# A change to a kernel

A Trainium2 kernel in raw Bass. Each change is traced through the code before it is run; then its result is given, and at the end why.

## The inputs

From the reference program:

~~~python
D_MODEL = 1024
BATCH = 1
SEQ = 512
DEPTH = 2
CHUNK = 64
LEFT_CHUNKS = 8
BAND = LEFT_CHUNKS + 1
N_HEADS = 16
HEAD_DIM = D_MODEL // N_HEADS
D_ATT = N_HEADS * HEAD_DIM
REL_CLIP = 128
N_REL = 2 * REL_CLIP + 1
D_RNN = ((4 * D_MODEL // 3 + 127) // 128) * 128
RNN_BLOCKS = 16
RNN_BLOCK_DIM = D_RNN // RNN_BLOCKS
CONV_WIDTH = 4
LRU_C = 8.0
D_FF = ((8 * D_MODEL // 3 + 127) // 128) * 128
EPS = 1e-6
IN_SPLITS = (D_RNN, 2 * D_RNN, 2 * D_RNN + D_ATT, 2 * D_RNN + 2 * D_ATT,
             2 * D_RNN + 3 * D_ATT, 2 * D_RNN + 3 * D_ATT + D_MODEL)
D_IN = 2 * D_RNN + 3 * D_ATT + 2 * D_MODEL
kernel_name = "hybrid_rglru_chunkattn_macaron"
_drawn_inputs = setup_inputs
def setup_inputs(seed: int = 0) -> dict:
    key = jax.random.key(seed)
    ks = jax.random.split(key, 32)
    nrm = lambda k, shape, scale: jax.random.normal(k, shape, jnp.float32) * scale
    gain = lambda k, shape: 1.0 + 0.02 * jax.random.normal(k, shape, jnp.float32)
    u = jax.random.uniform(ks[9], (DEPTH, D_RNN), jnp.float32, minval=0.9, maxval=0.999)
    a0 = u ** (1.0 / LRU_C)
    return {
        "x": nrm(ks[0], (BATCH, SEQ, D_MODEL), 1.0),
        "norm_ffn1": gain(ks[1], (DEPTH, D_MODEL)),
        "ffn1_w_gate": nrm(ks[2], (DEPTH, D_MODEL, D_FF), D_MODEL ** -0.5),
        "ffn1_w_up": nrm(ks[3], (DEPTH, D_MODEL, D_FF), D_MODEL ** -0.5),
        "ffn1_w_down": nrm(ks[4], (DEPTH, D_FF, D_MODEL), D_FF ** -0.5),
        "norm_mix": gain(ks[5], (DEPTH, D_MODEL)),
        "w_in": nrm(ks[6], (DEPTH, D_MODEL, D_IN), D_MODEL ** -0.5),
        "gate_bias": nrm(ks[7], (DEPTH, 2 * D_MODEL), 0.01),
        "conv_w": nrm(ks[8], (DEPTH, CONV_WIDTH, D_RNN), CONV_WIDTH ** -0.5),
        "conv_b": nrm(ks[10], (DEPTH, D_RNN), 0.01),
        "rg_w_a": nrm(ks[11], (DEPTH, RNN_BLOCKS, RNN_BLOCK_DIM, RNN_BLOCK_DIM), RNN_BLOCK_DIM ** -0.5),
        "rg_b_a": nrm(ks[12], (DEPTH, D_RNN), 0.01),
        "rg_w_x": nrm(ks[13], (DEPTH, RNN_BLOCKS, RNN_BLOCK_DIM, RNN_BLOCK_DIM), RNN_BLOCK_DIM ** -0.5),
        "rg_b_x": nrm(ks[14], (DEPTH, D_RNN), 0.01),
        "rg_lambda": jnp.log(a0) - jnp.log1p(-a0),
        "w_up_a": nrm(ks[15], (DEPTH, D_RNN, D_MODEL), D_RNN ** -0.5),
        "q_gain": gain(ks[16], (DEPTH, HEAD_DIM)),
        "k_gain": gain(ks[17], (DEPTH, HEAD_DIM)),
        "rel_table": nrm(ks[18], (DEPTH, N_HEADS, N_REL), 0.1),
        "w_up_b": nrm(ks[19], (DEPTH, D_ATT, D_MODEL), D_ATT ** -0.5),
        "w_out": nrm(ks[20], (DEPTH, D_MODEL, D_MODEL), D_MODEL ** -0.5),
        "norm_ffn2": gain(ks[21], (DEPTH, D_MODEL)),
        "ffn2_w_gate": nrm(ks[22], (DEPTH, D_MODEL, D_FF), D_MODEL ** -0.5),
        "ffn2_w_up": nrm(ks[23], (DEPTH, D_MODEL, D_FF), D_MODEL ** -0.5),
        "ffn2_w_down": nrm(ks[24], (DEPTH, D_FF, D_MODEL), D_FF ** -0.5),
    }
def setup_inputs(seed=0):
    import zlib
    import numpy as np
    out = dict(_drawn_inputs(seed))
    spreads = {}
    factors = {'norm_ffn1': 4.392,
     'norm_mix': 5.79,
     'gate_bias': 8.0,
     'rg_b_a': 23.293,
     'rg_b_x': 8.0,
     'q_gain': 8.0,
     'k_gain': 8.0,
     'rel_table': 7.362,
     'norm_ffn2': 4.984,
     'conv_b': 3.129}
    for name, (base, spread) in spreads.items():
        noise = np.random.default_rng([zlib.crc32(name.encode()), seed]).standard_normal(out[name].shape)
        drawn = base * np.exp(spread * noise) if base else spread * noise
        out[name] = __import__('jax').numpy.asarray(drawn.astype(out[name].dtype))
    for name, factor in factors.items():
        out[name] = (out[name] * factor).astype(out[name].dtype)
    return out
~~~

## The kernel

This version passes the check below. Parts that the changes do not touch are left out, as marked.

~~~python
from contextlib import ExitStack
import numpy as np
import concourse.bass as bass
from concourse import mybir
F32, F32R = mybir.dt.float32, mybir.dt.float32r
ACT, ALU = mybir.ActivationFunctionType, mybir.AluOpType
P = 128
D, S, DEPTH = 1024, 512, 2
HEADS, HD, CHUNK = 16, 64, 64
REL_CLIP, CONV, LRU_C, EPS = 128, 4, 8.0, 1e-6
RNN = ((4 * D // 3 + P - 1) // P) * P
RB = RNN // 16
FF = ((8 * D // 3 + P - 1) // P) * P
KD, KR, KF, KS = D // P, RNN // P, FF // P, S // P
PAIR = 2 * P
TURNS = FF // PAIR
SLOTS, AHEAD = 4, 3
IDLE_TURNS = (16, 4)
CW = 4 * PAIR
# ... lines 20 to 40 stand in the diff
G11B = [(0, 3), (3, 6), (6, 9), (9, 11)]
UP_A = [G11A, G11A, G11B, G11B]
XR_CHUNKS = (KR // 2) * len(G8) + 1
FFN_CHUNKS = TURNS * 4 + (KD // 2) * len(G22)
MIX_CHUNKS = 2 * XR_CHUNKS + RG_CHUNKS + sum(map(len, UP_A)) + 2 * KD + 2 * KD + KD + KD + KD
CHUNKS = 2 * FFN_CHUNKS + MIX_CHUNKS
BEFORE_ATTENTION = FFN_CHUNKS + MIX_CHUNKS - 3 * KD
PAR, NPAR = {}, 0
for _name, _n in (("ffn1_next", KD), ("mix", KD), ("ffn2", KD), ("gate", 2 * KD), ("conv_w", CONV * KR),
                  ("conv_b", KR), ("b_a", KR), ("b_x", KR), ("lam", KR), ("q_gain", 1), ("k_gain", 1)):
# ... lines 51 to 58 left out
TURNED = [(0, KS * P, (0,)), (KS * P, KS * P, (1, 3)), (2 * KS * P, 2 * P, (2,))]
# ... lines 60 to 64 left out
PER_TURN = {"hi_made": 4, "lo_made": 4, "chunk_begun": 4, "for_dve": 4, "silu_made": 2, "to_split": 2,
            "split_hi": 2, "split_lo": 2,
# ... lines 67 to 75 left out
class Counts:
    def __init__(self, sems, starts):
        self.names = {id(s): n for n, s in sems.items()}
        self.all = {n: Count(starts.get(n, 0)) for n in sems}
        self.open = {}
    def step(self, sem, by=1):
        self.all[self.names[id(sem)]].n += by
    def made(self, sem, by=1):
        self.step(sem, by)
        return by
    def now(self, sem, back=0):
        self.step(sem, -back)
        v = self.all[self.names[id(sem)]].value()
        self.step(sem, back)
        return v
    def next(self, sem, by=1):
        self.step(sem, by)
        return self.now(sem)
    def enter(self, kind, table, reg, first=0):
        self.open[kind] = (table, first, {n: c.n for n, c in self.all.items()})
        for n, c in self.all.items():
            c.loops[kind] = (reg, table.get(n, 0))
            c.n -= first * table.get(n, 0)
    def leave(self, kind, passes):
        table, first, before = self.open.pop(kind)
        for n, c in self.all.items():
            per = table.get(n, 0)
            made = c.n + first * per - before[n]
            assert made in (0, per), (kind, n, made, per)
            c.n = before[n] + made * (passes - first)
            del c.loops[kind]
def trunk(nc, x_in, w_gate1, w_up1, w_down1, w_in, rg_band, w_up_a, w_up_b, w_out, w_gate2, w_up2, w_down2,
# ... lines 108 to 111 left out
    with ctx:
        def sb(name, shape, dt=F32):
            return ctx.enter_context(nc.sbuf_tensor(name, shape, dt))
        def views(*parts):
            made = []
            with ExitStack() as scope:
                for n, (name, shape, dt) in enumerate(parts):
                    made.append(scope.enter_context(nc.sbuf_tensor(name, shape, dt)))
            return made
        def sem(name):
            return ctx.enter_context(nc.semaphore(name))
# ... lines 123 to 134 left out
        h_hi, h_lo = views(("h_hi", [P, KD, S], F32R), ("h_lo", [P, KD, S], F32R))
        y_tok, = views(("y_tok", [P, KS, D], F32))
        sb("h_and_y_tok", [P, 2, KD, S])
        raw = sb("raw", [P, SLOTS, CW])
        whi, wlo = sb("whi", [P, SLOTS, CW], F32R), sb("wlo", [P, SLOTS, CW], F32R)
        tmp = sb("tmp", [P, 2, S])
        square = sb("square", [P, 2, S])
        rstd = square[:, 0, :]
        rstd_mix = sb("rstd_mix", [P, S])
        square_hi, square_lo = sb("square_hi", [P, 2, S], F32R), sb("square_lo", [P, 2, S], F32R)
# ... lines 145 to 152 stand in the diff
        q, k, ya_out, gb_out, v, p0, p1, pt0, band2, pt1_tail = views(
            ("q", [P, KD, S], F32), ("k", [P, KD, S], F32), ("ya_out", [P, KD, S], F32), ("gb_out", [P, KD, S], F32),
            ("v", [P, KS, D], F32), ("p0", [P, TRI], F32), ("p1", [P, TRI], F32), ("pt0", [P, TRI], F32),
            ("band2", [P, S], F32), ("pt1_tail", [P, TRI - 2 * S], F32))
        o_hi, o_lo = views(("o_hi", [P, KD, S], F32R), ("o_lo", [P, KD, S], F32R))
        _, m_hi, m_lo = views(("pad_h", [P, 4 * N], F32), ("m_hi", [P, KD, S], F32R), ("m_lo", [P, KD, S], F32R))
        x_tok, _, rel_t = views(("x_tok", [P, KS, D], F32), ("pad_r", [P, 4 * N + KS * D + 3 * TRI - KS * D], F32),
                                ("rel_t", [DEPTH * HEADS, RELROW], F32))
        prob = [p0, p1]
        qk = [q, k]
        pt = [[pt0[:, at:at + width] for at, width, _ in TURNED],
              [square[:, 0, :], square[:, 1, :], pt1_tail[:, :]]]
        bias_of = [tmp[:, 0, :], tmp[:, 1, :], band2[:, :]]
        ps = ctx.enter_context(nc.psum_tensor("ps", [P, 8, S], F32))
        hi_made, lo_made, chunk_begun = sem("hi_made"), sem("lo_made"), sem("chunk_begun")
        raw_loaded = [sem(f"raw_loaded{s}") for s in range(SLOTS)]
        for_act, for_dve = sem("for_act"), sem("for_dve")
        bank_read = [sem(f"bank_read{b}") for b in range(8)]
        silu_made = sem("silu_made")
# ... lines 172 to 178 stand in the diff
        scan_step, soft_step = sem("scan_step"), sem("soft_step")
        lam_exp, decay_made = sem("lam_exp"), sem("decay_made")
        gelu_made, qk_made, qk_rstd = sem("gelu_made"), sem("qk_made"), sem("qk_rstd")
        scored, exp_made, inv_made = sem("scored"), sem("exp_made"), sem("inv_made")
        late_prob, early_prob = sem("late_prob"), sem("early_prob")
        turned, heads_out = [sem(f"turned{e}") for e in range(2)], sem("heads_out")
        gb_made, gb_act, ga_act = sem("gb_made"), sem("gb_act"), sem("ga_act")
        col_turned, xr_scaled = sem("col_turned"), sem("xr_scaled")
        band_masked = sem("band_masked")
        band_loaded = [sem(f"band_loaded{n}") for n in range(BANDS_HELD)]
        par_loaded = sem("par_loaded")
# ... lines 190 to 196 stand in the diff
            "diff_made": diff_made, "drive_made": drive_made, "scan_step": scan_step, "soft_step": soft_step,
            "lam_exp": lam_exp, "decay_made": decay_made, "gelu_made": gelu_made, "qk_made": qk_made,
            "qk_rstd": qk_rstd, "scored": scored, "exp_made": exp_made, "inv_made": inv_made,
            "late_prob": late_prob, "early_prob": early_prob, "heads_out": heads_out,
            "gb_made": gb_made, "gb_act": gb_act, "ga_act": ga_act, "col_turned": col_turned, "xr_scaled": xr_scaled,
            "band_masked": band_masked, "par_loaded": par_loaded,
            **{f"turned{e}": turned[e] for e in range(2)},
            **{f"bank_read{b}": bank_read[b] for b in range(8)},
            **{f"raw_loaded{s}": raw_loaded[s] for s in range(SLOTS)},
            **{f"band_loaded{n}": band_loaded[n] for n in range(BANDS_HELD)}}
        par_free, gain_loaded = sem("par_free"), sem("gain_loaded")
        x_loaded = [sem(f"x_loaded{n}") for n in range(2 * KS)]
        rel_loaded, rel_padded, rel_stored, consts_made = (
            sem("rel_loaded"), sem("rel_padded"), sem("rel_stored"), sem("consts_made"))
        out_made, out_stored = [sem(f"out_made{h}") for h in range(2)], sem("out_stored")
        end_turned = [sem(f"end_turned{h}") for h in range(2)]
# ... lines 213 to 220 left out
        def mix_bank(n):
            return 2 + n % 6
        XR_T, RG_T, YR_T, G_T, UA_T, QK_T = np.cumsum([0, KR, 2 * KR, KR, KD, KD]).tolist()
        V_BANKS = [4, 5, 2, 3, 6, 4, 5, 7]
        UB_T, OUT_T = 0, KD
        TURN_BANK, OUT_BANK, GB_BANK = ((4, 5), (1, 3), (4, 5)), 6, 7
        def score_at(t, e, i):
            b = {3: 2 * e + 1, 2: 2 * e, 1: TURN_BANK[2][e] if t else 2 * e + 1, 0: 2 * e}[i]
            at = 3 * P if i == 0 and t else 0
            return b, slice(at, at + (i + 1) * P)
        block = ctx.enter_context(nc.Block())
        @block.sync
        def _(sp):
            C = counts(lo_made=0)
            place = [0]
            def load(src, shape):
                s = place[0] % SLOTS
                place[0] += 1
                sp.wait_ge(lo_made, C.next(lo_made))
                n = int(np.prod(shape))
                dst = raw[:, s, 0:n].rearrange("p (a b) -> p a b", a=shape[0]) if len(shape) == 2 else raw[:, s, 0:n]
                sp.dma_start(dst, src).then_inc(raw_loaded[s], 16)
# ... lines 243 to 249 left out
            def ffn(w_gate, w_up, w_down, l, behind_first=None):
                g_, u_ = rows(w_gate, KD), rows(w_up, KD)
                if behind_first:
                    for w in (g_, u_):
                        for a, b in G8:
                            load(w[:, bass.ds(l * KD + a, 4), 0:PAIR], (4, PAIR))
                            if w is g_ and a == 0:
                                behind_first()
                first = 1 if behind_first else 0
                with sp.Fori(first, TURNS) as i:
                    C.enter("turn", PER_TURN, i, first)
                    for w in (g_, u_):
                        for a, b in G8:
# ... lines 263 to 268 stand in the diff
                    at = slice(part * D // 2, (part + 1) * D // 2)
                    for n in range(KS):
                        sp.dma_start(x_tok[:, n, at], x_t[:, n, at]).then_inc(x_loaded[part * KS + n], 16)
            for l in range(DEPTH):
                final = l == DEPTH - 1
                if l:
                    sp.wait_ge(par_free, l)
                    sp.dma_start(par[:, :].rearrange("p (a n) -> p a n", a=1),
                                 params.rearrange("l p n -> p l n")[:, bass.ds(l, 1), :]).then_inc(par_loaded, 16)
                ffn(w_gate1, w_up1, w_down1, l, None if l else x_in_tiles)
                win = rows(w_in, KD)
                for base, band in ((XR0, False), (0, True), (YR0, False)):
# ... lines 281 to 286 stand in the diff
                        pairs(w_in, KD, l, base, KR // 2, G8)
                        load(win[:, bass.ds(l * KD, KD), base + (KR - 1) * P:base + KR * P], (KD, P))
                pairs(w_in, KD, l, G0, KD // 2, G8)
                pairs(w_up_a, KR, l, 0, KD // 2, UP_A)
                pairs(w_in, KD, l, Q0, KD, G8)
                sp.wait_ge(band_masked, C.next(band_masked))
                sp.wait_ge(rel_stored, 32)
                def band_of(head):
                    n = head % BANDS_HELD
                    rows_ = rel_band[:, :, :].rearrange("h p n -> p h n")[:, bass.ds(l * HEADS + head, 1), :]
                    for p_, w_ in ((0, S - CHUNK), (CHUNK, S)):
                        sp.dma_start(bias_of[n][p_:p_ + CHUNK, 0:w_].rearrange("p (a n) -> p a n", a=1),
# ... lines 299 to 305 left out
                for t in range(KD + 1):
# ... lines 307 to 310 left out
                    if t >= 2:
                        sp.wait_ge(exp_made, C.next(exp_made, 2 * KS))
# ... lines 313 to 323 left out
            for c, (a, b) in enumerate(ENDS):
                for n in range(2):
                    sp.wait_ge(out_made[n], c + 1)
                    sp.dma_start(out_t[:, n * half:(n + 1) * half, a * P:b * P],
                                 y_tok[:, n * half:(n + 1) * half, a * P:b * P]).then_inc(out_stored, 16)
            sp.wait_ge(out_stored, 2 * len(ENDS) * 16)
        @block.gpsimd
        def _(pool):
# ... lines 332 to 335 left out
            nc.gpsimd.memset(ones[:, :].bitcast(F32), 1.0).then_inc(chunk_begun, AHEAD)
# ... lines 337 to 344 left out
            def lo(c, s):
                pool.wait_ge(hi_made, c + 1)
                nc.gpsimd.tensor_tensor(wlo[:, s, :], raw[:, s, :], whi[:, s, :].bitcast(F32), ALU.subtract
                                        ).then_inc(lo_made, 1)
            for c in range(AHEAD):
                lo(c, c)
            for l in range(DEPTH):
                final = l == DEPTH - 1
                with pool.Fori(0, BEFORE_ATTENTION // SLOTS - 1) as n:
                    for s in range(SLOTS):
                        lo(n * SLOTS + (l * CHUNKS + AHEAD + s), (AHEAD + s) % SLOTS)
                def ring(c):
                    lo(l * CHUNKS + BEFORE_ATTENTION + c, (BEFORE_ATTENTION + c) % SLOTS)
# ... lines 358 to 363 left out
                with pool.Fori(0, (CHUNKS - BEFORE_ATTENTION - KD) // SLOTS - final) as n:
                    for s in range(SLOTS):
                        lo(n * SLOTS + (l * CHUNKS + BEFORE_ATTENTION + KD + AHEAD + s), (AHEAD + s) % SLOTS)
                if final:
                    lo(DEPTH * CHUNKS - 1, SLOTS - 1)
        @block.scalar
        def _(act):
            C = counts()
            place = [0]
            def ring(n=1):
                for _ in range(n):
                    s = place[0] % SLOTS
                    place[0] += 1
                    act.wait_ge(chunk_begun, C.next(chunk_begun))
                    act.wait_ge(raw_loaded[s], C.next(raw_loaded[s], 16))
                    nc.scalar.activation(whi[:, s, :], raw[:, s, :], ACT.Copy).then_inc(hi_made, C.made(hi_made))
            def col(name, j=0):
                return par[:, PAR[name] + j:PAR[name] + j + 1]
            def read(b, dst, func, **how):
                act.wait_ge(for_act, C.next(for_act))
                nc.scalar.activation(dst, ps[:, b, :], func, **how).then_inc(bank_read[b], C.made(bank_read[b]))
            def hi_of(dst, src):
                act.wait_ge(to_split, C.next(to_split))
                nc.scalar.activation(dst, src, ACT.Copy).then_inc(split_hi, C.made(split_hi))
# ... lines 388 to 404 left out
            def high(t, src, gain):
                nc.scalar.activation(h_hi[:, t, :], src, ACT.Identity, scale=gain).then_inc(split_hi, C.made(split_hi))
# ... lines 407 to 411 left out
            def ffn(gains, ends=False, first=None, behind=None, ahead=2):
# ... lines 413 to 415 left out
                if first:
                    first()
# ... lines 418 to 447 left out
            for t in range(KD):
                act.wait_ge(for_act, C.next(for_act))
# ... lines 450 to 452 left out
            for t in range(KD):
                if t < KD // 2:
                    C.step(bank_read[t])
                else:
                    act.wait_ge(split_lo, t + 1)
# ... lines 458 to 470 left out
            for l in range(DEPTH):
# ... lines 472 to 480 left out
                def conv_init(t):
                    act.wait_ge(xr_scaled, C.next(xr_scaled))
                    nc.scalar.activation(u[:, t, :], ps[:, mix_bank(XR_T + t), :], ACT.Identity,
                                         scale=col("conv_w", (CONV - 1) * KR + t), bias=col("conv_b", t)
                                         ).then_inc(conv_begun, C.made(conv_begun))
                def conv_hi(t):
                    C.step(bank_read[mix_bank(XR_T + t)])
                    act.wait_ge(bank_read[mix_bank(XR_T + t)], C.now(bank_read[mix_bank(XR_T + t)]))
                    nc.scalar.activation(u_hi[:, t, :], u[:, t, :], ACT.Copy).then_inc(split_hi, C.made(split_hi))
# ... lines 490 to 506 left out
                for m in range(KR):
                    for g in range(2):
                        while chunks * BPC <= rg_at(m, g)[-1]:
# ... lines 510 to 513 left out
                        read(mix_bank(RG_T + 2 * m + g), gate[:, m % 2, :] if g else r[:, m, :], ACT.Sigmoid,
                             bias=col("b_x" if g else "b_a", m))
                act.wait_ge(bank_read[mix_bank(RG_T + 2 * KR - 1)], C.now(bank_read[mix_bank(RG_T + 2 * KR - 1)]))
# ... lines 517 to 539 left out
                for t in range(KR + 2):
                    if t < KR:
                        b = mix_bank(YR_T + t)
# ... lines 543 to 552 left out
                for t in range(KD):
                    if t % 2 == 0 and t:
                        ring(1 if t == 2 else 2)
                    b = mix_bank(G_T + t)
# ... lines 557 to 562 left out
                for t in range(KD):
                    C.step(bank_read[mix_bank(UA_T + t)])
# ... lines 565 to 574 left out
                for t in range(0, 2 * KD, 2):
                    ring(2)
                    for n in (t, t + 1):
                        b = mix_bank(QK_T + n)
# ... lines 579 to 595 left out
                def exps(t, blocks):
                    for i in blocks:
                        for e in range(2):
                            b, _ = score_at(t, e, i)
# ... lines 600 to 609 left out
                for t in range(KD):
                    for g, parts in enumerate(zip(*pt)):
                        for e, part in enumerate(parts):
# ... lines 613 to 621 left out
                    nc.scalar.activation(o_hi[:, t, :], ps[:, OUT_BANK, :], ACT.Copy
                                         ).then_inc(split_hi, C.made(split_hi))
                    C.step(bank_read[OUT_BANK])
                    C.step(bank_read[GB_BANK])
                for t in range(KD):
# ... lines 627 to 632 left out
                    if t % 2:
                        for n in (t - 1, t):
                            C.step(bank_read[mix_bank(UB_T + n)])
                            hi_of(m_hi[:, n, :], tmp[:, n % 2, :])
                for t in range(KD):
                    if t % 2 == 0:
                        ring(2)
                    renewed(t, mix_bank(OUT_T + t), col("ffn2", t))
                ffn(lambda t: next_gain[:, t:t + 1], final)
            for c, (a, b) in enumerate(ENDS):
# ... lines 643 to 645 left out
        @block.vector
        def _(dve):
# ... lines 648 to 650 left out
            def lo_of(dst, src, hi):
                dve.wait_ge(split_hi, C.next(split_hi))
                nc.vector.tensor_tensor(dst, src, hi.bitcast(F32), ALU.subtract).then_inc(split_lo, C.made(split_lo))
# ... lines 654 to 659 left out
            def low(t, src, gain):
                dve.wait_ge(split_hi, C.next(split_hi))
                nc.vector.scalar_tensor_tensor(h_lo[:, t, :], src, gain, h_hi[:, t, :].bitcast(F32), ALU.mult,
                                               ALU.subtract).then_inc(split_lo, C.made(split_lo))
# ... lines 664 to 669 left out
            def sum_low():
                C.step(square_used)
                dve.wait_ge(norm_hi, C.next(norm_hi))
                nc.vector.scalar_tensor_tensor(square_lo[:, 0, :], square[:, 1, :], 1.0,
                                               square_hi[:, 0, :].bitcast(F32), ALU.mult, ALU.subtract
# ... lines 675 to 681 left out
            def ffn(gain, ends=False, behind=None):
                with dve.Fori(0, TURNS) as i:
# ... lines 684 to 688 left out
                    for m in range(2):
                        dve.wait_ge(split_lo, C.now(split_lo, 1 - m))
# ... lines 691 to 698 left out
                    for m in range(2):
                        at = bass.ds((i * 2 + m) * S, S)
                        lo_of(act_lo[:, :, :].rearrange("p k s -> p (k s)")[:, at], tmp[:, m, :],
                              act_hi[:, :, :].rearrange("p k s -> p (k s)")[:, at])
# ... lines 703 to 739 left out
            for l in range(DEPTH):
# ... lines 741 to 788 left out
                def conv(t):
                    b = mix_bank(XR_T + t)
                    dve.wait_ge(conv_begun, C.next(conv_begun))
                    for back in range(1, CONV):
                        ins = nc.vector.scalar_tensor_tensor(
                            u[:, t, back:S], ps[:, b, 0:S - back], col("conv_w", (CONV - 1 - back) * KR + t),
                            u[:, t, back:S], ALU.mult, ALU.add)
                        if back < CONV - 1:
                            ins.then_inc(conv_step, C.made(conv_step))
                            dve.wait_ge(conv_step, C.now(conv_step))
                        else:
                            ins.then_inc(bank_read[b], C.made(bank_read[b]))
                for t in range(0, KR, 2):
                    both = range(t, min(t + 2, KR))
                    for n in both:
                        xr_out(mix_bank(XR_T + n))
                    dve.wait_ge(xr_scaled, C.now(xr_scaled))
                    if t == 2:
                        dve.wait_ge(col_turned, C.next(col_turned))
                        nc.vector.tensor_copy(rstd_col[:, :], ps[:, 1, 0:S:P]).then_inc(bank_read[1], C.made(bank_read[1]))
# ... lines 809 to 815 stand in the diff
                    dve.wait_ge(bank_read[mix_bank(RG_T + 2 * m + 1)], C.now(bank_read[mix_bank(RG_T + 2 * m + 1)]))
                    nc.vector.tensor_tensor(u[:, m, :], u[:, m, :], gate[:, m % 2, :], ALU.mult
                                            ).then_inc(gated, C.made(gated))
                def yr_out(t):
                    scaled(y[:, t, :], mix_bank(YR_T + t))
                def ga_out(t):
                    scaled(ya_out[:, t, :], mix_bank(G_T + t))
                for m in range(KR + 3):
                    if m in (3, 7, 11):
                        yr_out((m - 3) // 2)
                        yr_out((m - 3) // 2 + 1)
                    if m < KR:
                        dve.wait_ge(logs_made, C.next(logs_made))
                        nc.vector.tensor_tensor(scan[:, m, :], scan[:, m, :], gate[:, m % 2, :], ALU.subtract
# ... lines 830 to 847 left out
                for t in range(KR):
# ... lines 849 to 856 left out
                    lo_of(ya_lo[:, t, :], tmp[:, t % 2, :], ya_hi[:, t, :])
                    if t + 2 < KR:
                        dve.wait_ge(split_lo, C.now(split_lo))
                        gated_h(t + 2)
                dve.wait_ge(split_lo, C.now(split_lo))
# ... lines 862 to 866 left out
                for t in range(KD):
                    b = mix_bank(UA_T + t)
# ... lines 869 to 873 left out
                def square_rest(t):
                    dve.wait_ge(square_made, C.next(square_made))
                    nc.vector.tensor_tensor(square_lo[:, t % 2, :], square[:, t % 2, :],
                                            square_hi[:, t % 2, :].bitcast(F32), ALU.subtract
# ... lines 878 to 885 left out
                for t in range(2 * KD):
                    if t % 2 == 0:
                        for n in (t, t + 1):
                            scaled(qk[n // KD][:, n % KD, :], mix_bank(QK_T + n))
# ... lines 890 to 895 left out
                def biased(t, blocks):
                    if blocks is LATE:
# ... lines 898 to 900 left out
                    for i in blocks:
                        for e in range(2):
# ... lines 903 to 905 left out
                            elif (i, e) == (LATE[0], 0):
                                dve.wait_ge(scored, C.next(scored, 4))
                            elif (i, e) == (LATE[1], 0):
                                dve.wait_ge(scored, C.next(scored, 2))
                            elif (i, e) == (EARLY[0], 0):
# ... lines 911 to 916 left out
                def inverted(blocks):
                    at = slice(min(blocks), max(blocks) + 1)
                    dve.wait_ge(exp_made, C.next(exp_made, 2 * len(blocks)))
                    nc.vector.reciprocal(inv[:, :, at], total[:, :, at]).then_inc(inv_made, C.made(inv_made))
                def normalised(blocks, ready):
                    dve.wait_ge(inv_made, C.now(inv_made))
                    for i in blocks:
# ... lines 924 to 943 left out
                for t in range(KD):
# ... lines 945 to 958 left out
                    dve.wait_ge(split_hi, C.next(split_hi))
                    nc.vector.tensor_tensor(o_lo[:, t, :], ps[:, OUT_BANK, :], o_hi[:, t, :].bitcast(F32), ALU.subtract
                                            ).then_inc(bank_read[OUT_BANK], C.made(bank_read[OUT_BANK]))
                def merged(t):
                    b = mix_bank(UB_T + t)
# ... lines 964 to 972 left out
                for t in range(KD):
                    lo_of(m_lo[:, t, :], tmp[:, t % 2, :], m_hi[:, t, :])
                    if t + 2 < KD:
                        dve.wait_ge(split_lo, C.now(split_lo))
                        merged(t + 2)
                for t in range(KD):
                    b = mix_bank(OUT_T + t)
# ... lines 980 to 989 left out
        @block.tensor
        def _(pe):
            C = counts(square_used=2)
            place = [0]
            begun = [True]
            def chunk():
# ... lines 996 to 998 left out
                begun[0] = False
                return s
            def product(b, w_hi, w_lo, x_hi, x_lo, start, stop):
                ins = pe.matmul(ps[:, b, :], w_hi, x_lo, start=start, stop=False)
                if not begun[0]:
                    ins.then_inc(chunk_begun, C.made(chunk_begun))
                    begun[0] = True
                pe.matmul(ps[:, b, :], w_hi, x_hi, start=False, stop=False)
                return pe.matmul(ps[:, b, :], w_lo, x_hi, start=False, stop=stop)
            def columns(s, at, m):
                return whi[:, s, at + m * P:at + (m + 1) * P], wlo[:, s, at + m * P:at + (m + 1) * P]
            def pair(groups, kt, banks, hi, lo, ready, wait, behind=None):
                for g, (a, z) in enumerate(groups):
                    s = chunk()
                    for m, b in enumerate(banks):
                        if g == 0:
                            pe.wait_ge(bank_read[b], C.now(bank_read[b]))
                        for kk in range(a, z):
                            if wait and m == 0:
                                pe.wait_ge(split_lo, C.next(split_lo))
                            ins = product(b, *columns(s, (kk - a) * PAIR, m), hi[:, kk, :], lo[:, kk, :],
                                          kk == 0, kk == kt - 1)
                        if g == len(groups) - 1:
                            ins.then_inc(ready, C.made(ready))
# ... lines 1023 to 1025 left out
            def single(b, hi, lo, ready):
                s = chunk()
                pe.wait_ge(bank_read[b], C.now(bank_read[b]))
                for kk in range(KD):
                    ins = product(b, *columns(s, kk * P, 0), hi[:, kk, :], lo[:, kk, :], kk == 0, kk == KD - 1)
                ins.then_inc(ready, C.made(ready))
# ... lines 1032 to 1041 left out
            def end_turn(c):
                a, b = ENDS[c]
                for n in range(2):
                    block_ = end_block(n, c)
                    for t in range(KS // 2):
                        for f in range(a, b):
                            at = (n * KS // 2 + t) * P
                            ins = pe.transpose(block_[:, t, (f - a) * P:(f - a + 1) * P], x[:, f, at:at + P], ident[:, :])
                    ins.then_inc(end_turned[n], 1)
# ... lines 1051 to 1074 left out
            def turning(times, n):
                for _ in range(times):
# ... lines 1077 to 1079 left out
            def x_turned(part):
                for n in range(KS):
                    pe.wait_ge(x_loaded[part * KS + n], 16)
                    for t in range(part * KD // 2, (part + 1) * KD // 2):
                        ins = pe.transpose(ps[:, t, n * P:(n + 1) * P], x_tok[:, n, t * P:(t + 1) * P], ident[:, :])
                        if n == KS - 1:
                            ins.then_inc(for_act, C.made(for_act))
# ... lines 1087 to 1091 left out
            for l in range(DEPTH):
# ... lines 1093 to 1097 left out
                def columns_turned(g):
                    if g == 0:
                        pe.wait_ge(rstd_made, C.next(rstd_made))
                        pe.wait_ge(bank_read[1], C.now(bank_read[1]))
                        for n in range(KS):
                            at = slice(n * P, (n + 1) * P)
                            ins = pe.transpose(ps[:, 1, at], rstd_mix[:, at], ident[:, :])
                        ins.then_inc(col_turned, C.made(col_turned))
                        C.step(bank_read[1])
                for t in range(0, KR - 1, 2):
                    pair(G8, KD, (mix_bank(XR_T + t), mix_bank(XR_T + t + 1)), h_hi, h_lo, for_dve, t == 0,
# ... lines 1109 to 1141 stand in the diff
                for t in range(0, KD, 2):
                    pair(G8, KD, (mix_bank(G_T + t), mix_bank(G_T + t + 1)), h_hi, h_lo, for_dve, False)
                for t in range(0, KD, 2):
                    pair(UP_A[t // 2], KR, (mix_bank(UA_T + t), mix_bank(UA_T + t + 1)), ya_hi, ya_lo, for_dve,
                         t == 0)
                def head_sums(t):
                    for n in (t, t + 1):
                        C.step(square_made)
                        pe.wait_ge(square_split, C.next(square_split))
                        pe.wait_ge(bank_read[n % 2], C.now(bank_read[n % 2]))
# ... lines 1152 to 1155 left out
                for t in range(0, 2 * KD, 2):
                    pair(G8, KD, (mix_bank(QK_T + t), mix_bank(QK_T + t + 1)), h_hi, h_lo, for_dve, False)
                    if t:
                        head_sums(t - 2)
                def scores(t, blocks):
                    for i in blocks:
                        for e in range(2):
                            b, _ = score_at(t, e, i)
                            if i or not t:
                                pe.wait_ge(bank_read[b], C.now(bank_read[b]))
                        for e in range(2):
                            b, part = score_at(t, e, i)
                            head = slice(e * HD, (e + 1) * HD)
                            pe.matmul(ps[:, b, part], q[head, t, i * P:(i + 1) * P], k[head, t, 0:(i + 1) * P],
                                      start=True, stop=True).then_inc(scored, C.made(scored))
                    for i in blocks:
                        for e in range(2):
                            C.step(bank_read[score_at(t, e, i)[0]])
                for half in range(2):
                    for a in range(0, KD, 2):
                        s = chunk()
                        for t in range(KS):
# ... lines 1178 to 1180 left out
                            for kk in (a, a + 1):
                                at = (kk - a) * S
                                tok = slice(t * P, (t + 1) * P)
                                w = whi[:, s, at:at + S]
                                ins = pe.matmul(ps[:, b, :], h_lo[:, kk, tok], w, start=kk == 0, stop=False)
                                if not begun[0]:
                                    ins.then_inc(chunk_begun, C.made(chunk_begun))
                                    begun[0] = True
                                pe.matmul(ps[:, b, :], h_hi[:, kk, tok], w, start=False, stop=False)
                                ins = pe.matmul(ps[:, b, :], h_hi[:, kk, tok], wlo[:, s, at:at + S], start=False,
                                                stop=kk == KD - 1)
                            if a == KD - 2:
                                ins.then_inc(for_dve, C.made(for_dve))
# ... lines 1194 to 1201 left out
                def gate_b(kks):
                    if kks[0] == 0:
                        pe.wait_ge(bank_read[GB_BANK], C.now(bank_read[GB_BANK]))
                    for kk in kks:
                        ins = product(GB_BANK, *columns(gb_slot, kk * P, 0), h_hi[:, kk, :], h_lo[:, kk, :],
                                      kk == 0, kk == KD - 1)
                    if kk == KD - 1:
                        ins.then_inc(gb_made, C.made(gb_made))
                        C.step(bank_read[GB_BANK])
                def turn(g):
                    _, _, keys = TURNED[g]
                    for e in range(2):
                        pe.wait_ge(bank_read[TURN_BANK[g][e]], C.now(bank_read[TURN_BANK[g][e]]))
                        at = 0
                        for j in keys:
                            for i in range(j, KS):
                                ins = pe.transpose(ps[:, TURN_BANK[g][e], at:at + P],
                                                   prob[e][:, tri(i) + j * P:tri(i) + (j + 1) * P], ident[:, :])
                                at += P
                        ins.then_inc(turned[e], C.made(turned[e]))
                        C.step(bank_read[TURN_BANK[g][e]])
                def weighted(t):
                    for b in (*TURN_BANK[0], *TURN_BANK[1], OUT_BANK):
                        pe.wait_ge(bank_read[b], C.now(bank_read[b]))
                    for g, (_, _, keys) in enumerate(TURNED):
                        at = 0
                        for j in keys:
                            for e in range(2):
                                head = 2 * t + e
                                ins = pe.matmul(ps[e * HD:(e + 1) * HD, OUT_BANK, j * P:S],
                                                v[:, j, head * HD:(head + 1) * HD], pt[e][g][:, at:at + (KS - j) * P],
                                                start=j == 0, stop=j == TURNED[-1][2][-1])
                            at += (KS - j) * P
                    ins.then_inc(heads_out, C.made(heads_out))
# ... lines 1236 to 1248 left out
                for m in range(2):
                    b = mix_bank(UB_T + m)
                    pe.wait_ge(bank_read[b], C.now(bank_read[b]))
                    for kk in range(*G8[0]):
                        product(b, *columns(s, kk * PAIR, m), o_hi[:, kk, :], o_lo[:, kk, :], kk == 0, False)
                s = chunk()
                pe.wait_ge(bank_read[OUT_BANK], C.now(bank_read[OUT_BANK]))
                for m in range(2):
                    b = mix_bank(UB_T + m)
                    for kk in range(*G8[1]):
                        ins = product(b, *columns(s, (kk - G8[1][0]) * PAIR, m), o_hi[:, kk, :], o_lo[:, kk, :],
                                      False, kk == KD - 1)
                    ins.then_inc(for_dve, C.made(for_dve))
                    C.step(bank_read[b])
                for t in range(2, KD, 2):
                    pair(G8, KD, (mix_bank(UB_T + t), mix_bank(UB_T + t + 1)), o_hi, o_lo, for_dve, False)
                for t in range(0, KD, 2):
                    pair(G8, KD, (mix_bank(OUT_T + t), mix_bank(OUT_T + t + 1)), m_hi, m_lo, for_dve, t == 0)
# ... lines 1267 to 1272 left out
def kernel(**inputs):
    import concourse.bacc as bacc
    from concourse.bass_utils import run_bass_kernel_spmd as run
    a = {n: np.ascontiguousarray(v) for n, v in inputs.items()}
    def tiles(v):
        return v.reshape(DEPTH, -1, P).transpose(0, 2, 1)
    conv = a["conv_w"].reshape(DEPTH, CONV * RNN)
    params = np.concatenate(
        [tiles(v) for v in (np.roll(a["norm_ffn1"], -1, axis=0), a["norm_mix"], a["norm_ffn2"], a["gate_bias"])]
        + [tiles(conv)]
# ... lines 1283 to 1295 stand in the diff
        "x": a["x"], "w_gate1": a["ffn1_w_gate"], "w_up1": a["ffn1_w_up"], "w_down1": a["ffn1_w_down"],
        "w_in": a["w_in"], "rg_band": band, "w_up_a": a["w_up_a"], "w_up_b": a["w_up_b"], "w_out": a["w_out"],
        "w_gate2": a["ffn2_w_gate"], "w_up2": a["ffn2_w_up"], "w_down2": a["ffn2_w_down"], "params": params,
        "rel_rev": rel, "first_gain": tiles(a["norm_ffn1"])[0],
    }
    arrays = {f"in_{n}": np.ascontiguousarray(v) for n, v in arrays.items()}
    nc = bacc.Bacc("TRN2", target_bir_lowering=False, num_devices=1, dynamic_dma_scratch_size=SCRATCH)
    args = [nc.dram_tensor(n, v.shape, mybir.dt.from_np(v.dtype), kind="ExternalInput").ap()
            for n, v in arrays.items()]
    args.append(nc.dram_tensor("out", (1, S, D), F32, kind="ExternalOutput").ap())
    trunk(nc, *args)
    return run(nc, [arrays], core_ids=[0]).results[0]["out"]
~~~

## The check

Each version is built for the chip and then run in the instruction-level simulator with its race detector on. The run must end, and the outputs must be finite and agree with the reference within bounds. A version can fail by a data race, a semaphore race, a deadlock, NaN or inf, wrong values, a read of memory that it has not written, or a refusal by the build. The simulator fills memory that was never written with NaN and refuses most reads of bytes that still belong to an earlier tile. The race detector takes semaphore waits and drains, with what follows from them, as order. Queue order serves between TensorE's matmuls and transposes, except in the row-tile case below; on another engine it does not order a compute instruction's write after an earlier compute instruction's read, whatever the distance. It also counts as data races, when nothing orders them, two engines on one PSUM bank and 32-partition quadrant, reads included; two matmuls from different row tiles of one tiling mode into one bank and quadrant; and two Pool instructions in which different Q7 cores both read or both write the same 16 partitions, the cores being counted from each operand's start partition. A wait on an engine's compute instruction covers its earlier compute instructions. Most reads of SBUF or PSUM bytes last written under another tensor's name are refused, padding included.

## Change 1, to the kernel above

~~~diff
--- before.py
+++ after.py
@@ -20,21 +20,18 @@
 XR0, YR0, Q0 = 0, RNN, 2 * RNN
 K0, V0, G0 = Q0 + D, Q0 + 2 * D, Q0 + 3 * D
 HALF = P // 2
+def neighbours(m):
+    return m * P % RB, -(m + 1) * P % RB
+PACKED = [m for m in range(KR) if all(0 < n <= HALF for n in neighbours(m))]
+PACKS_HELD = 2
 def rg_blocks():
-    blocks = []
-    for m in range(KR):
-        below, above = m * P % RB, -(m + 1) * P % RB
-        if 0 < below <= HALF and 0 < above <= HALF:
-            blocks += [(m, [(0, m, 0, P)]), (m, [(0, m - 1, HALF, P), (1, m + 1, 0, HALF)]),
-                       (m, [(1, m, 0, P)]), (m, [(0, m + 1, 0, HALF), (1, m - 1, HALF, P)])]
-        else:
-            blocks += [(m, [(g, k, 0, P)]) for g in range(2) for k in (m - 1, m, m + 1) if 0 <= k < KR]
-    return blocks
+    return [(m, g, k) for m in range(KR) for g in range(2)
+            for k in ((m, None) if m in PACKED else [k for k in (m - 1, m, m + 1) if 0 <= k < KR])]
 BLOCKS = rg_blocks()
 BPC = CW // P - 1
 RG_CHUNKS = -(-len(BLOCKS) // BPC)
 def rg_at(m, g):
-    return [n for n, (of, parts) in enumerate(BLOCKS) if of == m and any(p[0] == g for p in parts)]
+    return [n for n, block in enumerate(BLOCKS) if block[:2] == (m, g)]
 G8 = [(0, 4), (4, 8)]
 G22 = [(0, 4), (4, 8), (8, 12), (12, 16), (16, 20), (20, 22)]
 G11A = [(0, 4), (4, 8), (8, 11)]
@@ -145,8 +142,9 @@
         R = KR * S
         act_hi, act_lo, gate, _ = views(("act_hi", [P, KF, S], F32R), ("act_lo", [P, KF, S], F32R),
                                         ("gate", [P, 2, S], F32), ("pad_f", [P, 2048 - 8], F32))
-        u, u_hi, u_lo, r = views(("u", [P, KR, S], F32), ("u_hi", [P, KR, S], F32R), ("u_lo", [P, KR, S], F32R),
-                                 ("r", [P, KR, S], F32))
+        u, u_parts, r, _, packed = views(("u", [P, KR, S], F32), ("u_parts", [P, 2, KR, S], F32R), ("r", [P, KR, S], F32),
+                                         ("pad_p", [P, 2 * S], F32), ("packed", [P, PACKS_HELD, 2, S], F32R))
+        u_hi, u_lo = u_parts[:, 0, :, :], u_parts[:, 1, :, :]
         _, scan, y = views(("pad_a", [P, R], F32), ("scan", [P, KR, S], F32), ("y", [P, KR, S], F32))
         ya_hi, _, ya_lo = views(("ya_hi", [P, KR, S], F32R), ("pad_b", [P, 2 * R], F32), ("ya_lo", [P, KR, S], F32R))
         TRI, N = P * (KS * (KS + 1) // 2), KD * S
@@ -172,7 +170,8 @@
         square_made, square_used, rstd_made = sem("square_made"), sem("square_used"), sem("rstd_made")
         square_split = sem("square_split")
         norm_hi, norm_split = sem("norm_hi"), sem("norm_split")
-        halves_done = sem("halves_done")
+        u_split = sem("u_split")
+        pack_loaded = [sem(f"pack_loaded{n}") for n in range(PACKS_HELD)]
         to_split, split_hi, split_lo = sem("to_split"), sem("split_hi"), sem("split_lo")
         conv_begun, conv_step, gated, tanh_made = sem("conv_begun"), sem("conv_step"), sem("gated"), sem("tanh_made")
         logs_made, diff_made, drive_made = sem("logs_made"), sem("diff_made"), sem("drive_made")
@@ -190,7 +189,7 @@
         counted = {
             "hi_made": hi_made, "lo_made": lo_made, "chunk_begun": chunk_begun, "for_act": for_act,
             "silu_made": silu_made, "for_dve": for_dve, "square_made": square_made, "square_used": square_used, "square_split": square_split, "norm_hi": norm_hi, "norm_split": norm_split,
-             "halves_done": halves_done,
+             "u_split": u_split,
             "rstd_made": rstd_made,
             "to_split": to_split, "split_hi": split_hi, "split_lo": split_lo, "conv_begun": conv_begun,
             "conv_step": conv_step, "gated": gated, "tanh_made": tanh_made, "logs_made": logs_made,
@@ -263,6 +262,14 @@
                             load(w[:, bass.ds(l * KD + a, 4), bass.ds(i * PAIR, PAIR)], (4, PAIR))
                     C.leave("turn", TURNS)
                 pairs(w_down, KF, l, 0, KD // 2, G22)
+            def pack(l, i, m):
+                at = l * len(PACKED) + i
+                sp.wait_ge(u_split, l * KR + m + 2)
+                if i >= PACKS_HELD:
+                    sp.wait_ge(for_act, KD + l * 2 * KR + 2 * (PACKED[i - PACKS_HELD] + 1))
+                for to, k in ((0, m - 1), (HALF, m + 1)):
+                    sp.dma_start(packed[to:to + HALF, at % PACKS_HELD, :, :].bitcast(F32), u_parts[HALF - to:P - to, :, k, :].bitcast(F32)
+                                 ).then_inc(pack_loaded[at % PACKS_HELD], 16)
             def x_in_tiles():
                 x_t = x_in.rearrange("b (t p) d -> p (b t) d", p=P)
                 for part in range(2):
@@ -281,6 +288,9 @@
                     if band:
                         bands = rg_band.rearrange("l p n -> p l n")
                         for c in range(RG_CHUNKS):
+                            for i, m in enumerate(PACKED):
+                                if c == (2, 2, 5, 6, 7)[i]:
+                                    pack(l, i, m)
                             n = min(BPC, len(BLOCKS) - c * BPC) * P
                             load(bands[:, bass.ds(l, 1), c * BPC * P:c * BPC * P + n], (1, n))
                     else:
@@ -809,7 +819,9 @@
                     for n in both:
                         conv(n)
                     for n in both:
-                        lo_of(u_lo[:, n, :], u[:, n, :], u_hi[:, n, :])
+                        dve.wait_ge(split_hi, C.next(split_hi))
+                        nc.vector.tensor_tensor(u_lo[:, n, :], u[:, n, :], u_hi[:, n, :].bitcast(F32), ALU.subtract
+                                                ).then_inc(u_split, C.made(u_split))
                 for m in range(KR):
                     C.step(bank_read[mix_bank(RG_T + 2 * m)])
                     C.step(bank_read[mix_bank(RG_T + 2 * m + 1)])
@@ -1109,33 +1121,26 @@
                          {0: norm_behind, 2: columns_turned}.get(t))
                 single(mix_bank(XR_T + KR - 1), h_hi, h_lo, for_dve)
                 seen = 0
-                for n, (m, parts) in enumerate(BLOCKS):
+                for n, (m, g, kk) in enumerate(BLOCKS):
                     if n % BPC == 0:
                         s = chunk()
-                    while seen <= max(kk for _, kk, _, _ in parts):
-                        pe.wait_ge(split_lo, C.next(split_lo))
+                    while seen <= (m if kk is None else kk):
+                        pe.wait_ge(u_split, C.next(u_split))
                         seen += 1
-                    for g, _, _, _ in parts:
-                        b = mix_bank(RG_T + 2 * m + g)
-                        if n == rg_at(m, g)[0]:
-                            pe.wait_ge(bank_read[b], C.now(bank_read[b]))
-                    if len(parts) == 2:
-                        pe.wait_ge(halves_done, C.now(halves_done))
-                    at = slice(n % BPC * P, (n % BPC + 1) * P)
-                    for i, (w, u_) in enumerate(((whi, u_lo), (whi, u_hi), (wlo, u_hi))):
-                        for g, kk, r0, r1 in parts:
-                            b = mix_bank(RG_T + 2 * m + g)
-                            done = i == 2 and n == rg_at(m, g)[-1]
-                            ins = pe.matmul(ps[:, b, :], w[r0:r1, s, at], u_[r0:r1, kk, :],
-                                            start=i == 0 and n == rg_at(m, g)[0], stop=done)
-                            if not begun[0]:
-                                ins.then_inc(chunk_begun, C.made(chunk_begun))
-                                begun[0] = True
-                            if done:
-                                ins.then_inc(for_act, C.made(for_act))
-                                C.step(bank_read[b])
-                            elif i == 2 and len(parts) == 2:
-                                ins.then_inc(halves_done, C.made(halves_done))
+                    b = mix_bank(RG_T + 2 * m + g)
+                    first, last = n == rg_at(m, g)[0], n == rg_at(m, g)[-1]
+                    if first:
+                        pe.wait_ge(bank_read[b], C.now(bank_read[b]))
+                    if kk is None:
+                        at = l * len(PACKED) + PACKED.index(m)
+                        pe.wait_ge(pack_loaded[at % PACKS_HELD], (at // PACKS_HELD + 1) * 32)
+                        x_hi, x_lo = packed[:, at % PACKS_HELD, 0, :], packed[:, at % PACKS_HELD, 1, :]
+                    else:
+                        x_hi, x_lo = u_hi[:, kk, :], u_lo[:, kk, :]
+                    ins = product(b, *columns(s, n % BPC * P, 0), x_hi, x_lo, first, last)
+                    if last:
+                        ins.then_inc(for_act, C.made(for_act))
+                        C.step(bank_read[b])
                 for t in range(0, KR - 1, 2):
                     pair(G8, KD, (mix_bank(YR_T + t), mix_bank(YR_T + t + 1)), h_hi, h_lo, for_dve, False)
                 single(mix_bank(YR_T + KR - 1), h_hi, h_lo, for_dve)
@@ -1283,13 +1288,15 @@
         + [tiles(a[n]) for n in ("conv_b", "rg_b_a", "rg_b_x", "rg_lambda")]
         + [np.concatenate([a[n], a[n]], axis=1)[:, :, None] for n in ("q_gain", "k_gain")], axis=2)
     band = np.zeros((DEPTH, P, len(BLOCKS) * P), np.float32)
-    for n, (m, g, kk) in [(n, (m, g, kk)) for n, (m, parts) in enumerate(BLOCKS) for g, kk, _, _ in parts]:
+    for n, m, g, kk, to, lo, hi in [
+            (n, m, g, k, to, lo, hi) for n, (m, g, kk) in enumerate(BLOCKS)
+            for k, to, lo, hi in ([(kk, 0, 0, P)] if kk is not None else [(m - 1, 0, HALF, P), (m + 1, HALF, 0, HALF)])]:
         for blk in range(RNN // RB):
-            r0, r1 = max(blk * RB, kk * P), min((blk + 1) * RB, (kk + 1) * P)
+            r0, r1 = max(blk * RB, kk * P + lo), min((blk + 1) * RB, kk * P + hi)
             c0, c1 = max(blk * RB, m * P), min((blk + 1) * RB, (m + 1) * P)
             if r0 < r1 and c0 < c1:
                 w = a["rg_w_x" if g else "rg_w_a"]
-                band[:, r0 - kk * P:r1 - kk * P, n * P + c0 - m * P:n * P + c1 - m * P] = \
+                band[:, to + r0 - kk * P - lo:to + r1 - kk * P - lo, n * P + c0 - m * P:n * P + c1 - m * P] = \
                     w[:, blk, r0 - blk * RB:r1 - blk * RB, c0 - blk * RB:c1 - blk * RB]
     rel = a["rel_table"][:, :, ::-1].reshape(DEPTH * HEADS, RELW)
     arrays = {
~~~

### Trace

1. Hunks in order.
   - Helpers: `BLOCKS` becomes (m, g, k) triples with k = None for a packed neighbour block; `PACKED`, `PACKS_HELD` = 2, and `rg_at` follows.
   - SBUF views: `u_hi` and `u_lo` become slices of `u_parts`; `pad_p` and `packed` are new.
   - Semaphores: `halves_done` goes; `u_split` and `pack_loaded[0..1]` come, and `counted` gets `u_split`.
   - Sync queue: `pack` issues two SBUF-to-SBUF DMAs, called before RG loads c = 2, 2, 5, 6, 7.
   - VectorE: the `u_lo` subtraction increments `u_split` instead of `split_lo`.
   - TensorE: the half-row matmuls become full 128-row `product` calls.
   - Host: `band` rows are laid out to match.

2. Helper numbers. RNN = 1408, RB = 88, KR = 11. The (below, above) pairs are m=1 (40, 8), m=3 (32, 16), m=5 (24, 24), m=7 (16, 32), m=9 (8, 40). The even m fail: 0 below, or 80, 72, 64 with 72, 56 with 80, or 0 above. So `PACKED` = [1, 3, 5, 7, 9], five entries for the five-entry tuple. Blocks per m are 4, 4, 6, 4, 6, 4, 6, 4, 6, 4, 4, which is 52. With BPC = 7, RG_CHUNKS is 8 and the last chunk has 3 blocks.

3. Values. For m = 1, `packed[0:64]` takes partitions 64..127 of tile 0, and `packed[64:128]` takes 0..63 of tile 2. The host uses (m-1, to 0, lo 64, hi 128) and (m+1, to 64, lo 0, hi 64), so `to + r0 - kk * P - lo` lands on the same rows. At most 64 rows of each neighbour are needed. The sums are the same.

4. Operands. Both DMA sides are [64, 2, 512], partitions come from dim 0, and both are bitcast to F32, so there is no cast on the sync queue. `packed` is written under its own name before TensorE reads it. `u_hi` and `u_lo` are written and read as `u_parts`. Sizes match.

5. TensorE. Do the removed `halves_done` waits leave a row-tile conflict? Every new RG matmul has 128 rows, so no two row tiles meet in a bank. `first` still waits on `bank_read[b]`, and `last` increments `for_act`. The two waits left with nothing to guard.

6. `u_split`. VectorE increments it 11 times a layer. TensorE steps it until `seen` = 11, at block (10, g, 10). The sync wait `l * KR + m + 2` covers tiles 0..m+1: 3 for m=1, 11 for m=9, 14 for m=1 in layer 1. VectorE waited `split_hi` before each, so `u_hi` is covered too. Any scalar-engine count of `split_lo` in lines 490 to 506 is left out.

7. `pack_loaded`. Layer 0 uses slots 0, 1, 0, 1, 0; layer 1 uses 1, 0, 1, 0, 1. Two DMAs give 32; TensorE waits 32, 32, 64, 64, 96, then 96 on slot 1 for at = 5. Can a later pack fill an earlier wait? Pack i ≥ 2 first waits `for_act`: 8 + 4 = 12 for i = 2, which is after both gates of m = 1, so after both TensorE waits. In layer 1 the first two packs sit behind the new `u_split`, itself after the layer 0 work. On the printed increments, 8 from `x_turned` and 22 a layer, the totals agree.

8. Deadlock? m=1's packed blocks are 5 and 7, in RG chunks 0 and 1. Pack 0 is issued after load 1 and waits only for the `u_split` of XR tiles 0..2. Pack 2, before load 5, needs m=1 done, at block 7. Packed blocks 25 and 27 for m=5 lie in chunk 3, already loaded. Pack 3, before load 6, needs m=3 done at block 17, chunk 2. Pack 4, before load 7, needs m=5 done at block 27, chunk 3. None needs a load behind itself. The scalar order between `conv_hi` and `ring` is left out, so this rests on the printed edges.

9. Reads of `u_parts` by the DMAs against `scan` and `y`, which overlay it. TensorE waits every pack before m=9's `for_act`, and those bytes are reused only after the gates; the printed scalar wait on the last RG bank comes after these reads.

10. Addresses of the view region, in bytes from its base. `u` 0 to 22528, `u_parts` to 67584, `r` to 90112, `pad_p` to 94208 (the bytes of `gate`), `packed` 94208 to 102400. `pad_f` ended at 102368, so the region grows by 32 bytes. The SBUF total cannot be formed, because lines 123 to 134 and `SCRATCH` are left out; this small growth stays a risk.

11. Who else owns 94208 to 102400? `pt0` starts at 92160, `band2` is 97280 to 99328, `pt1_tail` ends at 100352, and `m_lo` is 81920 to 98304. Those are used in attention and later; layer 1 packs come after them through `u_split`. `rel_t` is different. Its start is 16384 for `x_tok` plus 4·(4·4096 + 3840) = 80896, which is 97280. It has 32 partitions.

12. So `rel_t` overlays `packed` slot 0: that slot is 94208 to 98304, its low half 96256 to 98304, and `rel_t` begins inside it on partitions 0..31. Slot 1 begins at 98304 and is met if the row is longer than 1 KiB; RELROW is left out. Before the change these bytes held no tensor between FFN1 and attention, since `gate` ends at 94208.

13. Is the DMA that reads `rel_t` finished before pack 0? The wait that states this is `sp.wait_ge(rel_stored, 32)`, after the Q0 loads, just before `band_of` may overwrite `band2`. In layer 0 pack 0 is issued well before it. `pack` waits `u_split` and, for i ≥ 2, `for_act`; neither follows from `rel_stored` in any printed line. The Trainium skill's DMA page on issuing engines and ordering says that the ordering a kernel author has between two DMAs is the completion semaphore, and that sharing a queue is not a substitute. Could another engine have waited `rel_stored` earlier? The lines with the load, pad and store are left out; none printed does.

14. Consequence. The store very likely ends long before RG in time, so values would survive. The race detector takes waits and drains, with what follows from them, as order, not time, and sees a DMA write to bytes at 97280 with an earlier DMA read that nothing orders before it.

15. Weighing. Values, TensorE work, semaphore totals and load order close on the printed lines. The new `packed` buffer takes bytes of `rel_t` ahead of the only printed `rel_stored` wait; that is independent of schedule unless an unseen wait exists. Space (32 bytes) and an unseen `split_lo` count come behind it. The forecast is a data race on `rel_t` and `packed` in layer 0.

Verdict before the run: it fails with a data race (chance of passing: 33 in 100).

### Result

The version passed the check. It also gave the right result on a Trainium2 chip.

## Why change 1 passed

A near version was refused by the build:

~~~text
ValueError: only gpsimd can initiate dmas that cast (dtypes that differ, or float32r to float32r), but attempted to cast in_=AP(tensor=SBTensorHandle(name='u_parts', shape=VecI64([128, 2, 11, 512]), dtype=dt.float32r, base_partition=0, manual_sbuf_range=None, manual_base_name=None, donated_from=None), offset=720896, ap=[[11264, 64], [5632, 2], [1, 512]], const_val=None, runtime_checks=(), dep_tracking_offset=None) to out=AP(tensor=SBTensorHandle(name='packed', shape=VecI64([128, 2, 2, 512]), dtype=dt.float32r, base_partition=0, manual_sbuf_range=None, manual_base_name=None, donated_from=None), offset=0, ap=[[2048, 64], [512, 2], [1, 512]], const_val=None, runtime_checks=(), dep_tracking_offs [cut]
~~~

From that version to this one:

~~~diff
--- before.py
+++ after.py
@@ -143,8 +143,7 @@
         act_hi, act_lo, gate, _ = views(("act_hi", [P, KF, S], F32R), ("act_lo", [P, KF, S], F32R),
                                         ("gate", [P, 2, S], F32), ("pad_f", [P, 2048 - 8], F32))
-        u, u_hi, u_lo, r = views(("u", [P, KR, S], F32), ("u_hi", [P, KR, S], F32R), ("u_lo", [P, KR, S], F32R),
-                                 ("r", [P, KR, S], F32))
-        _, u_parts, _, packed = views(("pad_u", [P, R], F32), ("u_parts", [P, 2, KR, S], F32R), ("pad_g", [P, R + 2 * S], F32),
-                                      ("packed", [P, PACKS_HELD, 2, S], F32R))
+        u, u_parts, r, _, packed = views(("u", [P, KR, S], F32), ("u_parts", [P, 2, KR, S], F32R), ("r", [P, KR, S], F32),
+                                         ("pad_p", [P, 2 * S], F32), ("packed", [P, PACKS_HELD, 2, S], F32R))
+        u_hi, u_lo = u_parts[:, 0, :, :], u_parts[:, 1, :, :]
         _, scan, y = views(("pad_a", [P, R], F32), ("scan", [P, KR, S], F32), ("y", [P, KR, S], F32))
         ya_hi, _, ya_lo = views(("ya_hi", [P, KR, S], F32R), ("pad_b", [P, 2 * R], F32), ("ya_lo", [P, KR, S], F32R))
@@ -270,5 +269,5 @@
                     sp.wait_ge(for_act, KD + l * 2 * KR + 2 * (PACKED[i - PACKS_HELD] + 1))
                 for to, k in ((0, m - 1), (HALF, m + 1)):
-                    sp.dma_start(packed[to:to + HALF, at % PACKS_HELD, :, :], u_parts[HALF - to:P - to, :, k, :]
+                    sp.dma_start(packed[to:to + HALF, at % PACKS_HELD, :, :].bitcast(F32), u_parts[HALF - to:P - to, :, k, :].bitcast(F32)
                                  ).then_inc(pack_loaded[at % PACKS_HELD], 16)
             def x_in_tiles():
~~~

The easiest place to break was the pair of copies in `pack`, issued on the sync queue between two F32R tensors. The near version wrote `packed[to:to + HALF, at % PACKS_HELD, :, :], u_parts[HALF - to:P - to, :, k, :]`. The build refused it: "only gpsimd can initiate dmas that cast (dtypes that differ, or float32r to float32r)". The printed source offset 720896 is 64 × 11264, so it is the first copy, for m = 1 and k = 0.

The rule is in the message and on the Trainium skill's DMA page: a float32r source is read as float32, so a float32r destination always casts, and casting is for GpSimd only. In this version `.bitcast(F32)` on both sides makes a plain copy of the same bytes.

The other edit makes `u_hi` and `u_lo` slices of `u_parts`, so the copy reads what was written under that tensor's name. In the near version they were separate tensors over those bytes. The check refuses most reads under another name, so a refusal there is likely had it built; not run.

Order is kept by `sp.wait_ge(u_split, l * KR + m + 2)` before the copy, the `for_act` wait before a slot is reused within a layer (the first two packs of layer 1 have only the `u_split` wait), and the wait for 32 per use on `pack_loaded` before `product`.

The trace in hindsight. Steps 14 and 15 went wrong. The overlap is real: `rel_t` starts at 16384 + 80896 = 97280, inside slot 0 of `packed` (94208 to 98304). Step 13 named `sp.wait_ge(rel_stored, 32)` as the only printed order after the store and said that the lines with the store are left out; from that, step 14 said the race detector would see an unordered DMA read. That was assumed: no printed line places the load, pad or store of `rel_t`, so neither their queue nor their waits could be counted as missing. The printed lines support an open question, not a finding. The pass shows that no race was reported there; which line gives the order is not pinned.

Step 4 closed the real build risk: both sides are bitcast, so nothing casts. It gave only a clause to this and did not quote the rule, and step 15 gave the deciding line no weight.

The counts in steps 2, 7, 8 and 10 hold on recount: 52 blocks, 8 chunks, waits of 32 to 96 up to at = 5, 32 bytes past the end of `pad_f`.

To carry over. When a change adds an SBUF copy between F32R tensors on a sync or scalar queue, check that both sides are bitcast to F32 and that the source is read under the name it was written by. Where two views overlap but the accesses of one are not printed, keep the overlap an open risk and not a race.
